# A change to a kernel

A Trainium2 kernel in Tile. Each change is traced through the code before it is run; then its result is given, and at the end why.

## The inputs

From the reference program:

~~~python
D_MODEL = 1024
BATCH = 1
SEQ = 256
DEPTH = 1
POOL_WIDTH = D_MODEL // 2
POOL_WINDOWS = (2, 4, 8, 16)
POOL_GROUPS = len(POOL_WINDOWS)
POOL_GROUP_DIM = POOL_WIDTH // POOL_GROUPS
HEAD_DIM = 64
ATTN_WIDTH = D_MODEL - POOL_WIDTH
ATTN_HEADS = ATTN_WIDTH // HEAD_DIM
MIX_WIDTH = POOL_WIDTH + ATTN_WIDTH
MOBA_BLOCK = 256
MOBA_TOPK = 3
Q_CHUNK = 128
ROPE_THETA = 10000.0
MEM_LEN = 256
XATTN_HEADS = 4
XATTN_HEAD_DIM = D_MODEL // XATTN_HEADS
D_FF = 2816
CONV_WIDTH = 3
EPS = 1e-6
GRID_W = 64
CTX_LEN = 256
N_HEADS = 6
QK_NOPE_DIM = 128
QK_ROPE_DIM = 64
V_HEAD_DIM = 128
Q_LORA_RANK = 384
KV_LORA_RANK = 256
MLA_WIDTH = N_HEADS * V_HEAD_DIM
FOURIER_GROUPS = 4
FOURIER_GROUP_DIM = 64
FOURIER_WIDTH = FOURIER_GROUPS * FOURIER_GROUP_DIM
MIX_WIDTH_2 = MLA_WIDTH + FOURIER_WIDTH
IN_PROJ_WIDTH = FOURIER_WIDTH + Q_LORA_RANK + KV_LORA_RANK + QK_ROPE_DIM
ROPE_BASE = 10000.0
Q_BLOCK = 128
N_EXPERTS = 32
TOP_K = 4
D_FF_2 = 1024
SWIGLU_LIMIT = 7.0
RMS_EPS = 1e-6
def setup_inputs(seed=0):
    out = dict(first_inputs(seed))
    for name, value in second_inputs(seed + 1).items():
        if name != "x":
            out[name + "_2"] = value
    return out
def setup_inputs(seed=0):
    import zlib
    import numpy as np
    out = dict(_drawn_inputs(seed))
    spreads = {}
    factors = {'q_norm_g': 2.785,
     'norm_xattn_g': 3.32,
     'xq_norm_g': 3.2,
     'conv_b': 4.195,
     'b_mod_2': 2.775,
     'norm_attn_pre_2': 3.139,
     'norm_attn_post_2': 3.244,
     'norm_ffn_post_2': 5.172,
     'norm_q_lat_2': 7.01,
     'norm_kv_lat_2': 5.187,
     'b_router_2': 3.148,
     'b_gate_2': 8.0,
     'b_up_2': 8.0,
     'b_down_2': 8.0}
    for name, (base, spread) in spreads.items():
        noise = np.random.default_rng([zlib.crc32(name.encode()), seed]).standard_normal(out[name].shape)
        drawn = base * np.exp(spread * noise) if base else spread * noise
        out[name] = __import__('jax').numpy.asarray(drawn.astype(out[name].dtype))
    for name, factor in factors.items():
        out[name] = (out[name] * factor).astype(out[name].dtype)
    return out
~~~

## The kernel

This version passes the check below. Parts that the changes do not touch are left out, as marked.

~~~python
from contextlib import ExitStack
import numpy as np
import concourse.bass as bass
import concourse.tile as tile
from concourse import mybir
from concourse._compat import with_exitstack
F32 = mybir.dt.float32
F32R = mybir.dt.float32r
BF16 = mybir.dt.bfloat16
I32 = mybir.dt.int32
U32 = mybir.dt.uint32
AF = mybir.ActivationFunctionType
# ... lines 13 to 17 left out
P = 128
T = 256
D = 1024
KD = D // P
DFF = 2816
NFF = DFF // P
NE = 32
SLOTS = 64
# ... lines 26 to 129 left out
for _k, _w in CHUNKS.items():
    CHUNK_AT[_k] = _o
# ... lines 132 to 138 stand in the diff
    flat = np.empty((WTOT,), np.float32)
    def put(key, a):
        a = np.ascontiguousarray(a).reshape(-1)
        assert a.size == P * CHUNKS[key], (key, a.shape)
        flat[CHUNK_AT[key]:CHUNK_AT[key] + a.size] = a
    def groups(name, w, order):
        v = w.reshape(2, 4, P, -1, 512)
        for g, src in enumerate(order):
            for h in range(2):
# ... lines 148 to 154 stand in the diff
    for j in range(4):
        c = np.arange(256 * j, 256 * j + 256)
        cols("w_out", i["w_out"][0], j, c)
        cols("w_xo", i["w_xo"][0], j, c)
    for j in range(NFF):
# ... lines 160 to 195 left out
class Program:
    def __init__(self):
        self.items = []
        self.filler = []
    def do(self, fn, *w):
        self.items.append((fn, w))
    def later(self, fn, *w):
        self.filler.append((fn, w))
    def fill(self, n):
        self.items += self.filler[:n]
        del self.filler[:n]
@with_exitstack
def network(ctx: ExitStack, tc: tile.TileContext, A, stage=99, dbg=None):
# ... lines 209 to 211 left out
    keep = ctx.enter_context(tc.tile_pool(name="keep", bufs=1, side="left"))
    small = ctx.enter_context(tc.tile_pool(name="small", bufs=2, side="left"))
    ring = [ctx.enter_context(tc.tile_pool(name="ringA", bufs=RING_A, side="left"))]
    def new(pool, shape, dt=F32, *, name, tag=None, bufs=None):
        kw = {}
        if bufs is not None:
            kw["bufs"] = bufs
        return pool.tile(shape, dt, name=name, tag=tag or name, **kw)
    pools = {}
    def open_pool(name, **kw):
        def fn():
            pools[name] = tc.alloc_tile_pool(name=name, bufs=2, reuse_waits="tile", **kw)
        return fn
    def close_pool(name):
        def fn():
            pools.pop(name).release()
        return fn
    def here(shape, dt=F32, **kw):
        return new(pools["stage"], shape, dt, **kw)
# ... lines 231 to 235 left out
    def V(name, j=0):
        return vec[:, VEC[name] + j:VEC[name] + j + 1]
    ident = C("ident", P)
# ... lines 239 to 257 left out
    def split(hi, lo, src, scale=None):
        if scale is None:
            nc.scalar.activation(hi, src, AF.Copy)
            nc.vector.tensor_tensor(lo, src, hi.bitcast(F32), op=ALU.subtract)
        else:
            nc.scalar.activation(hi, src, AF.Identity, scale=scale)
            nc.vector.scalar_tensor_tensor(lo, src, scale, hi.bitcast(F32), op0=ALU.mult, op1=ALU.subtract)
# ... lines 265 to 271 stand in the diff
    con["conA"] = new(keep, [P, NCON["conA"]], name="conA", tag="k8a")
    nc.scalar.dma_start(xT, A["xT"])
    nc.gpsimd.dma_start(vec, A["vec"])
    nc.gpsimd.dma_start(con["con"], A["con"])
    nc.gpsimd.dma_start(con["conA"], A["conA"])
    def bcast(name, n):
        t = new(keep, [P, n], name=name)
        nc.gpsimd.dma_start(t, bass.AP(tensor=A[name].tensor, offset=A[name].offset, ap=[[0, P], [1, n]]))
# ... lines 280 to 285 stand in the diff
    nc.gpsimd.memset(wf, 0.0)
    for g in range(4):
        o = 64 * (g % 2)
        nc.gpsimd.dma_start(wf[o:o + 64, g // 2, o:o + 64], A["w_fourier"][g])
    rows = new(keep, [P, 4, 512], name="rows", tag="k8b")
# ... lines 291 to 297 left out
    order = []
    where = {}
    def load_chunk(i):
        key = order[i]
# ... lines 302 to 305 left out
        W[key] = [w, None, None]
    def convert_chunk(i):
        key = order[i]
        if key[0][0] == "w_mod":
            return
        n = CHUNKS[key[0]]
        w = W[key][0]
        wh = new(pools["base"], [P, 2048], F32R, name="wh", bufs=HL)
        wl = new(pools["base"], [P, 2048], F32R, name="wl", bufs=HL)
        for o in range(0, n, 1024):
            e = min(n, o + 1024)
            split(wh[:, o:e], wl[:, o:e], w[:, o:e])
        W[key][1:] = [wh, wl]
    def emit():
        for n, (fn, w) in enumerate(prog.items):
            for key in w:
                where[key] = len(order)
# ... lines 323 to 337 stand in the diff
        nc.tensor.matmul(o, sl, mh, start=False, stop=stop, **kw)
    def mm_tok(o, ah, al, t, k, wh, wl, start, stop):
        a, b = ah[:, k, t * P:(t + 1) * P], al[:, k, t * P:(t + 1) * P]
        nc.tensor.matmul(o, a, wh, start=start, stop=False)
        nc.tensor.matmul(o, b, wh, start=False, stop=False)
        nc.tensor.matmul(o, a, wl, start=False, stop=stop)
    def groups(name, n_groups, acts, nk, n, ps_tag, done, width=512, how="do", tag=()):
        per = -(-nk // 2) if nk > 4 else nk
        def piece(g, h, halves):
# ... lines 347 to 363 stand in the diff
            for h in range(halves):
                yield piece(g, h, halves), g, h
    def tmp512(tag, bufs):
        return new(pools["base"], [P, 512], name=tag, bufs=bufs)
    def sumsq_col(src, name):
        acc = tmp512("sqacc", 1)
        for j in range(4):
            sq = tmp512("hsq", 3) if j else acc
            nc.scalar.activation(sq, src[:, 2 * j:2 * j + 2].rearrange("p a b -> p (a b)"), AF.Square)
            if j:
                nc.vector.tensor_tensor(acc, acc, sq, op=ALU.add)
        a2 = new(pools["base"], [P, T], name="sqsum", bufs=1)
# ... lines 376 to 382 stand in the diff
        nc.vector.tensor_copy(s, ps[:, 0:2])
        r0 = rms_scale(s, D, 2, name)
        r = new(keep, [P, 2], name="R_" + name)
# ... lines 386 to 397 stand in the diff
        h = new(pools["base"], [P, KD, T], F32R, name="ah")
        l = new(pools["base"], [P, KD, T], F32R, name="al")
        S[name] = (h, l)
# ... lines 401 to 406 left out
        ps = bank(tag)
# ... lines 408 to 410 left out
    def prep():
# ... lines 412 to 418 left out
        for i in range(2):
            for t in range(2):
                nc.vector.tensor_tensor(rope[:, i, t, 0], C("rope_c", 64, 64 * t), qkg[:, i], op=ALU.mult)
                for a in range(2):
                    nc.vector.tensor_tensor(rope[:, i, t, 1, 32 * a:32 * a + 32],
                                            C("rope_s", 32, 64 * t + 32 * a),
# ... lines 425 to 430 stand in the diff
        S["R0sq"] = r2
        prep()
    prog.do(open_pool("stage", side="right"))
    prog.do(lambda: start())
    def head_norm(ps, R, R2, t, nh, dh, dst):
# ... lines 436 to 440 left out
        nc.vector.tensor_scalar(a, s, R2[:, t:t + 1], 1.0 / dh, op0=ALU.mult, op1=ALU.mult)
        nc.vector.tensor_scalar(a, a, EPS, None, op0=ALU.add)
        y = rsqrt(a, nh, "h")
        nc.vector.tensor_scalar(y, y, R[:, t:t + 1], None, op0=ALU.mult)
# ... lines 445 to 460 stand in the diff
                                    rope[:, g, t, 1, 32 * a:32 * a + 32][:, None, :].to_broadcast([P, 8, 32]),
                                    op=ALU.mult)
        nc.vector.tensor_tensor(r3, r3, b, op=ALU.add)
        S["rot", g, t] = rot
    def in_trans(g):
        for t in range(2):
            ps = transposes(S.pop(("rot", g, t)), range(4))
            dst = (S["qT"], S["kT"])[g]
# ... lines 469 to 476 stand in the diff
        for i in range(2):
            hp = 2 * hq + i
            for j in range(2):
                r = slice(64 * j, 64 * j + 64)
                nc.tensor.matmul(bs[j][:, i * 256:i * 256 + W_], S["qT"][r, hp, t * P:(t + 1) * P],
# ... lines 482 to 516 left out
        ps = bank("a")
# ... lines 518 to 525 left out
                    nc.tensor.matmul(dst, S["v1"][:, kt, (2 * hp + j) * 64:(2 * hp + j) * 64 + 64], a,
                                     start=kt == 0, stop=kt == 1)
# ... lines 528 to 530 left out
    def pool_a(i):
        if i == 0:
            acts("mix1")
        ps = bank("m")
        for j in range(2):
            g = 2 * i + j
            for kt in range(2):
                nc.tensor.matmul(ps[:, j * 256 + kt * P:(j + 1) * 256], S["u1"][:, kt, g * P:(g + 1) * P],
                                 C("band", 256 - kt * P, g * 384 + kt * 256), start=kt == 0, stop=kt == 1)
        b = here([P, 2, T], name="pooled")
        nc.scalar.activation(b, ps.rearrange("p (a b) -> p a b", a=2), AF.Copy)
        S["pooled", i] = b
    def pool_b(i):
        b = S.pop(("pooled", i))
        ps = bank("m")
        h, l = S["mix1"]
        for j in range(2):
            g = 2 * i + j
            nc.tensor.matmul(ps[:, j * 256:(j + 1) * 256], S["poolw"][:, g], b[:, j], start=True, stop=True)
            split(h[:, g], l[:, g], ps[:, j * 256:(j + 1) * 256], V("pool_s", g))
    modT = new(keep, [P, 3, 16, 2], name="modT")
    def mod_step(r, k):
        def fn(w):
# ... lines 554 to 560 stand in the diff
                                 start=k == 0, stop=k == 7)
            if k == 7:
                m = tmp512("mrow", 2)
                nc.vector.tensor_tensor(m, ps, rows[:, r], op=ALU.add)
                S["mrow", r] = m
        return fn
    def mod_cols(r):
        m = S["mrow", r]
        ps = transposes(m, range(4))
# ... lines 570 to 603 left out
    def head_trans(key, g, dst, gname):
        dst = S[dst]
        for t in range(2):
            ps = transposes(S.pop((key, g, t)), range(4))
            p4 = ps.rearrange("p (h d t) -> p h d t", h=2, d=2)
            d4 = dst[:, 4 * g:4 * g + 4, t * P:(t + 1) * P].rearrange("p (h d) t -> p h d t", h=2)
            for dt in range(2):
                nc.scalar.activation(d4[:, :, dt], p4[:, :, dt], AF.Identity, scale=V(gname, dt))
# ... lines 612 to 633 stand in the diff
    prog.do(lambda: pv1(1))
    prog.do(close_pool("stage"))
    prog.do(open_pool("stage", side="right"))
    prog.do(lambda: mem_load())
    def add_out(name, key, src, nxt, gname, stat):
        def piece(j):
            def fn(w):
# ... lines 641 to 644 left out
                wh = w[1].rearrange("p (k n) -> p k n", k=KD)
                wl = w[2].rearrange("p (k n) -> p k n", k=KD)
                ps = bank("a")
                for i in range(2):
                    o = ps[:, i * 256:(i + 1) * 256]
# ... lines 650 to 660 stand in the diff
        acc = S[stat, "acc"]
        if j == 0:
            nc.scalar.activation(acc, xs, AF.Square)
        else:
            sq = tmp512("hsq", 3)
# ... lines 666 to 672 left out
    def end_stat(stat):
        acc = S.pop((stat, "acc"))
        a2 = new(pools["base"], [P, T], name="sqsum", bufs=1)
        nc.vector.tensor_tensor(a2, acc[:, :T], acc[:, T:], op=ALU.add)
        S[stat] = col_stat(a2, stat)
        r2 = new(keep, [P, 2], name=stat + "sq")
        nc.vector.tensor_tensor(r2, S[stat], S[stat], op=ALU.mult)
        S[stat + "sq"] = r2
# ... lines 681 to 683 left out
    def xq_done(g, t, ps):
        qn = here([P, 512], name="kn", bufs=4)
# ... lines 686 to 688 left out
        ps = bank("a")
# ... lines 690 to 702 left out
        ps = transposes(p.rearrange("p a b -> p (a b)"), range(4))
        nc.scalar.activation(S["ptx", g][:, :, :, t * P:(t + 1) * P],
                             ps.rearrange("p (a b t) -> p a b t", a=2, b=2), AF.Copy)
    def xpv(g):
# ... lines 707 to 710 left out
        for i in range(2):
# ... lines 712 to 718 left out
            split(h[:, 2 * hd:2 * hd + 2].rearrange("p a b -> p (a b)"),
                  l[:, 2 * hd:2 * hd + 2].rearrange("p a b -> p (a b)"), ps)
# ... lines 721 to 726 stand in the diff
    prog.do(xq[3][0], (("w_xq", 1, 1), 0))
    for fn, g, h in xm[:3]:
# ... lines 729 to 732 left out
    for fn, g, h in xm[3:5]:
# ... lines 734 to 742 left out
    prog.do(lambda: xscores(1, 0))
    prog.do(xm[7][0], (("w_xkv", 3, 1), 0))
    prog.do(lambda: xscores(1, 1))
    prog.do(lambda: xpv(0))
    prog.fill(4)
    prog.do(lambda: xtrans(1, 0))
    prog.do(lambda: xtrans(1, 1))
    prog.fill(2)
    prog.do(lambda: xpv(1))
    prog.do(close_pool("stage"))
    prog.do(open_pool("stage", side="right"))
    add_out("w_xo", "w_xo", "att2", "x2", "ffn_g", "R2")
    def ffn_start():
        S["Rb"] = rows_bcast(S["R2"], "R2")
        S["pads"] = []
        for i in range(2):
            pad = here([P, 2, T + 2], name="pad%d" % i, bufs=1)
            S["pads"].append(pad)
            nc.vector.memset(pad[:, :, 0:2], 0.0)
    def up(j):
        def fn(w):
            h, l = S["x2"]
            wh = w[1].rearrange("p (k n) -> p k n", k=KD)
            wl = w[2].rearrange("p (k n) -> p k n", k=KD)
            ps = bank("m")
            for i in range(2):
                for k in range(KD):
# ... lines 770 to 796 stand in the diff
                S["acc"] = [bank("a") for _ in range(4)]
            acc = S["acc"]
            wh = w[1].rearrange("p (k n) -> p k n", k=2)
# ... lines 800 to 833 stand in the diff
        h, l = acts(name)
        Rb = rows_bcast(R, name)
        for k in range(KD):
            tf = tmp512("hsq", 3)
            t, f = tf[:, :T], tf[:, T:]
            nc.vector.tensor_tensor(t, src[:, k], Rb, op=ALU.mult)
            nc.scalar.activation(f, t, AF.Identity, bias=modT[:, 0, k, s:s + 1], scale=A1[:, s, k:k + 1])
            split(h[:, k], l[:, k], f)
    def ctx_start():
# ... lines 843 to 850 stand in the diff
        nc.scalar.activation(sq[:, :n], ps[:, :n], AF.Square, accum_out=s)
        r = rms_scale(s, n, 1, name)
        y = here([P, n], name="lat%d" % n, bufs=2)
        nc.scalar.activation(y, ps[:, :n], AF.Identity, scale=r)
        return y
    def kv_done(side):
        def done(g, t, ps):
            S["kvl", side, t] = latent(ps, 256, t, "kv")
            kr = here([P, 2, 2, 32], name="kr")
            if side:
                for i in range(2):
                    nc.vector.tensor_copy(kr[:, i].rearrange("p a b -> p (a b)"), ps[:, 256:320])
            else:
                rotate(ps[:, 256:320].rearrange("p (h a b) -> p h a b", h=1, a=2), t, kr[:, 0:1], 1)
                nc.vector.tensor_copy(kr[:, 1], kr[:, 0])
            S["kr", side, t] = kr
        return done
    def rotate(src, t, dst, nh):
        co = C("ax_c", 32, 32 * t)[:, None, :].to_broadcast([P, nh, 32])
        si = C("ax_s", 32, 32 * t)[:, None, :].to_broadcast([P, nh, 32])
        tmp = tmp512("hsq", 3)[:, :64 * nh].rearrange("p (h a b) -> p h a b", h=nh, a=2)
# ... lines 872 to 874 left out
        nc.vector.tensor_tensor(tmp[:, :, 1], src[:, :, 0], si, op=ALU.mult)
# ... lines 876 to 883 stand in the diff
            for i in range(2):
                nc.tensor.transpose(ps[:, i * P:(i + 1) * P], y[:, i * P:(i + 1) * P], ident)
            nc.tensor.transpose(ps[:, 256:384], S.pop(("kr", side, t)).rearrange("p a b c -> p (a b c)"), ident)
            for i in range(2):
                split(h[:, i, t * P:(t + 1) * P], l[:, i, t * P:(t + 1) * P], ps[:, i * P:(i + 1) * P], V("kvl_g", i))
            nc.scalar.activation(S["krT"][:, side * 256 + t * P:side * 256 + (t + 1) * P], ps[:, 256:384], AF.Copy)
        S["kv", side] = (h, l)
    def kv_up_k(side):
        def fn(w):
            h, l = S["kv", side]
# ... lines 894 to 900 stand in the diff
                        mm3(ps[:, j * 256:(j + 1) * 256], wh[:, k, hd * P:(hd + 1) * P], wl[:, k, hd * P:(hd + 1) * P],
                            h[:, k], l[:, k], k == 0, k == 1)
                nc.scalar.activation(S["knT"][:, 2 * i:2 * i + 2, side * 256:side * 256 + 256],
                                     ps.rearrange("p (a b) -> p a b", a=2), AF.Copy)
        return fn
    def kv_up_v(side):
        def fn(w):
            h, l = S.pop(("kv", side))
            wh = w[1][:, :1536].rearrange("p (k n) -> p k n", k=2)
# ... lines 910 to 933 stand in the diff
    def q_done(g, t, ps):
        S["ql", t] = latent(ps, 384, t, "q")
    for fn, g, h in groups("in2_q", 1, "x3", KD, 384, "a", q_done):
        prog.do(fn, (("in2_q", h), 0))
    prog.do(lambda: kv_trans(0))
    def four_in(w):
        h, l = S["x3"]
        wh = w[1].rearrange("p (k n) -> p k n", k=KD)
        wl = w[2].rearrange("p (k n) -> p k n", k=KD)
# ... lines 943 to 959 left out
    def q_rope(w):
        h, l = S["q"]
        wh = w[1][:, :1152].rearrange("p (k n) -> p k n", k=3)
        wl = w[2][:, :1152].rearrange("p (k n) -> p k n", k=3)
# ... lines 964 to 970 left out
    def q_nope(i):
        def fn(w):
            h, l = S["q"]
            wh = w[1][:, :1152].rearrange("p (k n) -> p k n", k=3)
            wl = w[2][:, :1152].rearrange("p (k n) -> p k n", k=3)
            for j in range(3):
                ps = bank("a")
                for k in range(3):
                    mm3(ps[:, :256], wh[:, k, j * P:(j + 1) * P], wl[:, k, j * P:(j + 1) * P], h[:, k], l[:, k],
                        k == 0, k == 2)
                nc.scalar.activation(S["qnT"][:, 3 * i + j], ps[:, :256], AF.Copy)
# ... lines 982 to 991 left out
    def mscores(hp, t):
        bs = [bank("a"), bank("a")]
# ... lines 994 to 997 left out
            nc.tensor.matmul(bs[j], S["qrT"][r, hp, t * P:(t + 1) * P], S["krT"][r, :], start=False, stop=True)
# ... lines 999 to 1014 left out
    def mpv(hp):
        pt = [S.pop(("ptm", 2 * hp + j)) for j in range(2)]
        ps = bank("a")
        for j in range(2):
            hd = 2 * hp + j
            for kt in range(4):
                nc.tensor.matmul(ps[:, j * 256:(j + 1) * 256], S["v2"][:, kt, hd * P:(hd + 1) * P], pt[j][:, kt],
                                 start=kt == 0, stop=kt == 3)
        h, l = S["mix2"]
# ... lines 1024 to 1030 stand in the diff
        nc.scalar.activation(f, ps, AF.Copy)
# ... lines 1032 to 1038 stand in the diff
        nc.scalar.activation(g, ps[:, :T], AF.Copy)
# ... lines 1040 to 1046 stand in the diff
    def x3_tok(i):
        t, half = divmod(i, 2)
# ... lines 1049 to 1055 stand in the diff
    prog.do(close_pool("stage"))
    prog.do(open_pool("stage", side="right"))
# ... lines 1058 to 1093 left out
        nc.scalar.activation(sq, ps, AF.Square, accum_out=ssq[:, t, g:g + 1])
# ... lines 1095 to 1109 left out
    for fn, g, h in groups("w_out2", 2, "mix2", KD, 512, "a", mix_done):
# ... lines 1111 to 1116 left out
    nc.vector.scalar_tensor_tensor(A2, modT[:, 2, 0:8, 0], 1.0, vec[:, VEC["ffnpre_g"]:VEC["ffnpre_g"] + 8],
                                   op0=ALU.add, op1=ALU.mult)
    sh2 = modT[:, 1, 8:16, 0]
    mw = ctx.enter_context(tc.tile_pool(name="mw", bufs=2, side="right", reuse_waits="tile"))
    ring.append(ctx.enter_context(tc.tile_pool(name="ringB", bufs=RING_B, side="left", reuse_waits="tile")))
# ... lines 1122 to 1131 stand in the diff
    NB1, NB2 = RING_A, RING_B
    def load_to(n):
        while state["n"] < min(n, len(seq)):
# ... lines 1135 to 1148 left out
    G = new(mw, [P, 2, P], name="G", bufs=1)
# ... lines 1150 to 1155 left out
    for t in range(2):
        hT = new(mw, [P, KD, P], name="hT", tag="xs2")
        for half in range(2):
# ... lines 1159 to 1161 left out
            for k in range(4):
                j = 4 * half + k
                nc.scalar.activation(hT[:, j], ps[:, k * P:(k + 1) * P], AF.Identity, bias=sh2[:, j:j + 1],
                                     scale=A2[:, j:j + 1])
# ... lines 1166 to 1202 left out
    def init_y():
        gt = new(mw, [NE, T], name="gt", bufs=1)
        bdn = new(mw, [NE, D], name="bdn", tag="xs2")
        nc.gpsimd.dma_start(bdn, A["b_down"])
        ps = pbank("d", 2)
        for t in range(2):
            nc.tensor.transpose(ps[:, t * P:(t + 1) * P], G[:, t], ident)
        nc.scalar.activation(gt, ps[:NE, :T], AF.Copy)
        for t in range(2):
            for h in range(2):
                ps = pbank("y", 2)
                nc.tensor.matmul(ps, gt[:, t * P:(t + 1) * P], bdn[:, 512 * h:512 * h + 512], start=True, stop=True)
                nc.vector.tensor_copy(y[:, t, 512 * h:512 * h + 512], ps)
    def select(es, b):
        n = len(es)
        sel = new(mw, [P, 2, n, SLOTS], name="sel%d" % n)
# ... lines 1219 to 1222 left out
        xs = new(mw, [P, KD, n * SLOTS], name="xs%d" % n, bufs=n)
        per = 512 // (n * SLOTS)
        for q in range(KD // per):
            ps = pbank("y", 2)
            for i in range(per):
                j = q * per + i
                for t in range(2):
                    nc.tensor.matmul(ps[:, i * n * SLOTS:(i + 1) * n * SLOTS], xn[:, t, j * P:(j + 1) * P],
                                     sel[:, t].rearrange("p a b -> p (a b)"), start=t == 0, stop=t == 1)
            for i in range(per):
                j = q * per + i
# ... lines 1234 to 1249 stand in the diff
        for m in range(2):
            ps = pbank("g", 3)
# ... lines 1252 to 1262 left out
            if m == 0:
                g = new(mw, [P, 512], name="hg", tag="h", bufs=4)
                nc.vector.tensor_scalar(g, ps, 7.0, None, op0=ALU.min)
                s = new(mw, [P, 512], name="hs", tag="h", bufs=4)
                nc.scalar.activation(s, g, AF.Sigmoid, scale=1.702)
                nc.vector.tensor_tensor(g, g, s, op=ALU.mult)
        u = new(mw, [P, 512], name="hu", tag="h", bufs=4)
# ... lines 1270 to 1276 stand in the diff
            nc.tensor.transpose(ps[:, q * P:(q + 1) * P], a[:, q:512:4], ident)
        nc.scalar.activation(aT, ps.rearrange("p (a b) -> p a b", a=4), AF.Copy)
        po = pbank("d", 2)
        for c in range(4):
            w = chunk[e, 2, c]
# ... lines 1282 to 1323 stand in the diff
        r2 = rms_scale(s2, D, 1, "y")
        nc.vector.scalar_tensor_tensor(y[:, t], y[:, t], r2, gates[:, 1], op0=ALU.mult, op1=ALU.mult)
        nc.vector.tensor_tensor(y[:, t], y[:, t], x4[:, t], op=ALU.add)
# ... lines 1327 to 1356 left out
def kernel(**inputs):
# ... lines 1358 to 1362 left out
    A = {k: nc.dram_tensor(k + "_dram", v.shape, mybir.dt.from_np(v.dtype), kind="ExternalInput").ap()
         for k, v in arrays.items()}
    A["out"] = nc.dram_tensor("out_dram", (T, D), F32, kind="ExternalOutput").ap()
# ... lines 1366 to 1369 left out
~~~

## The check

Each version is built for the chip and then run in the instruction-level simulator with its race detector on. The run must end, and the outputs must be finite and agree with the reference within bounds. A version can fail by a data race, a semaphore race, a deadlock, NaN or inf, wrong values, a read of memory that it has not written, or a refusal by the build. The simulator fills memory that was never written with NaN and refuses most reads of bytes that still belong to an earlier tile. Tile gives a tile its slot at its first write; tiles of one tag take their slots in the order in which the code first writes them, while other ready work may be reordered; a deadlock over slots is found when the kernel is built.

## Change 1, to the kernel above

~~~diff
--- before.py
+++ after.py
@@ -132,7 +132,7 @@
     _o += P * _w
 WTOT = _o
 RING_A = 4
-RING_B = 11
+RING_B = 9
 HL = 2
 MOD_PERM = np.arange(D).reshape(P, KD).T.reshape(-1)
 def pack_weights(i):
@@ -148,7 +148,7 @@
                 put((name, g, h), v[h, :, :, src, :].transpose(1, 0, 2))
     def cols(name, w, j, c):
         put((name, j), w.reshape(KD, P, -1)[:, :, c].transpose(1, 0, 2))
-    groups("w_in", i["w_in"][0], (1, 2, 3, 0))
+    groups("w_in", i["w_in"][0], (1, 0, 2, 3))
     groups("w_xq", i["w_xq"][0], (0, 1))
     groups("w_xkv", i["w_xkv"][0], (0, 1, 2, 3))
     groups("w_out2", i["w_out_2"][0], (0, 1))
@@ -265,7 +265,7 @@
     open_pool("base", side="right")()
     open_pool("psum", space=bass.MemoryType.PSUM)()
     def bank(tag):
-        return new(pools["psum"], [P, 512], name="ps_" + tag, tag=tag, bufs={"a": 4, "m": 2, "f": 2}[tag])
+        return new(pools["psum"], [P, 512], name="ps_" + tag, tag=tag, bufs={"a": 4, "m": 2, "f": 1, "g": 1}[tag])
     prog = Program()
     S = {}
     W = {}
@@ -280,6 +280,11 @@
         return t
     qkg = bcast("qkg", 128).rearrange("p (a b) -> p a b", a=2)
     brt = bcast("b_router", NE)
+    wrt = new(keep, [P, KD, NE], name="wrt")
+    bexp = new(keep, [P, 512], name="bexp")
+    def late_loads():
+        nc.gpsimd.dma_start(wrt, A["w_router"])
+        nc.gpsimd.dma_start(bexp, A["b_exp"])
     cT = new(keep, [P, 8, 32], name="cT")
     nc.gpsimd.dma_start(cT, A["cT"])
     wf = new(keep, [P, 2, P], name="wf")
@@ -323,15 +328,22 @@
                 order.append(key)
         nl = nv = 0
         for fn, w in prog.items:
-            last = where[w[-1]] if w else None
-            if last is not None:
-                while nl < min(len(order), last + RING_A):
+            after = None
+            if w:
+                at = where[w[-1]]
+                while nl < min(len(order), at + RING_A):
                     load_chunk(nl)
                     nl += 1
-                while nv < min(len(order), last + HL):
+                while nv <= at:
                     convert_chunk(nv)
                     nv += 1
-            fn(*[W.pop(k) for k in w])
+            after = fn(*[W.pop(k) for k in w])
+            if w:
+                while nv < min(len(order), at + 1 + HL) and nv < nl:
+                    convert_chunk(nv)
+                    nv += 1
+            if callable(after):
+                after()
     def mm3(o, sh, sl, mh, ml, start, stop, **kw):
         nc.tensor.matmul(o, sh, mh, start=start, stop=False, **kw)
         nc.tensor.matmul(o, sh, ml, start=False, stop=False, **kw)
@@ -347,17 +359,18 @@
             def fn(w):
                 ah, al = S[acts]
                 if h == 0:
-                    S[name, g] = [bank(ps_tag), bank(ps_tag)]
+                    S[name, g] = [bank(ps_tag[0]), bank(ps_tag[-1])]
                 wh = w[1][:, :per * n].rearrange("p (k n) -> p k n", n=n)
                 wl = w[2][:, :per * n].rearrange("p (k n) -> p k n", n=n)
-                for k in range(per):
+                todo = [(k, t) for k in range(per) for t in range(2)]
+                if h == halves - 1:
+                    todo.sort(key=lambda x: x[1])
+                for k, t in todo:
                     kk = h * per + k
-                    for t in range(2):
-                        mm_tok(S[name, g][t][:, :n], ah, al, t, kk, wh[:, k], wl[:, k], kk == 0, kk == nk - 1)
+                    mm_tok(S[name, g][t][:, :n], ah, al, t, kk, wh[:, k], wl[:, k], kk == 0, kk == nk - 1)
                 if h == halves - 1:
-                    for t in range(2):
-                        done(g, t, S[name, g][t])
-                    del S[name, g]
+                    bs = S.pop((name, g))
+                    return lambda: [done(g, t, bs[t]) for t in range(2)]
             return fn
         halves = nk // per
         for g in range(n_groups):
@@ -376,7 +389,7 @@
         nc.vector.tensor_tensor(a2, acc[:, :T], acc[:, T:], op=ALU.add)
         return col_stat(a2, name)
     def col_stat(acc, name):
-        ps = bank("m")
+        ps = bank("f")
         for t in range(2):
             nc.tensor.matmul(ps[:, t:t + 1], acc[:, t * P:(t + 1) * P], C("ones", 1), start=True, stop=True)
         s = new(small, [P, 2], name="cs_s")
@@ -386,12 +399,12 @@
         nc.vector.tensor_copy(r, r0)
         return r
     def rows_bcast(r, name):
-        ps = bank("m")
+        ps = bank("f")
         for t in range(2):
             rb = new(pools["base"], [P, P], name="rb")
             nc.vector.tensor_scalar(rb, C("ones", P), r[:, t:t + 1], None, op0=ALU.mult)
             nc.tensor.matmul(ps[:, t * P:(t + 1) * P], rb, ident, start=True, stop=True)
-        b = here([P, T], name="Rb", bufs=1)
+        b = here([P, T], name="Rb_" + name, bufs=1)
         nc.scalar.activation(b, ps[:, :T], AF.Copy)
         return b
     def acts(name):
@@ -425,6 +438,7 @@
                                             qkg[:, i, 32 - 32 * a:64 - 32 * a], op=ALU.mult)
     def start():
         split_in("x", xT, "mix_g")
+    def start_stat():
         S["R0"] = sumsq_col(xT, "x0")
         r2 = new(keep, [P, 2], name="R0sq")
         nc.vector.tensor_tensor(r2, S["R0"], S["R0"], op=ALU.mult)
@@ -445,16 +459,17 @@
         nc.vector.tensor_tensor(dst.rearrange("p (h d) -> p h d", h=nh), ps.rearrange("p (h d) -> p h d", h=nh),
                                 y[:, :, None].to_broadcast([P, nh, dh]), op=ALU.mult)
     def in_done(g, t, ps):
-        if g >= 2:
-            nc.scalar.activation((S["v1"], S["u1"])[g - 2][:, t], ps, AF.Identity, scale=S["R0"][:, t:t + 1])
+        if g in (1, 3):
+            nc.scalar.activation(S["u1" if g == 1 else "v1"][:, t], ps, AF.Identity, scale=S["R0"][:, t:t + 1])
             return
+        g //= 2
         rope = S["rope"]
-        qn = here([P, 512], name="qn")
+        qn = here([P, 512], name="qn", bufs=1)
         head_norm(ps, S["R0"], S["R0sq"], t, 8, 64, qn)
         q3 = qn.rearrange("p (h d) -> p h d", h=8)
         rot = here([P, 512], name="rot", bufs=4)
         r3 = rot.rearrange("p (h d) -> p h d", h=8)
-        b = here([P, 8, 64], name="rotb")
+        b = here([P, 8, 64], name="rotb", bufs=1)
         nc.vector.tensor_tensor(r3, q3, rope[:, g, t, 0][:, None, :].to_broadcast([P, 8, 64]), op=ALU.mult)
         for a in range(2):
             nc.vector.tensor_tensor(b[:, :, 32 * a:32 * a + 32], q3[:, :, 32 - 32 * a:64 - 32 * a],
@@ -469,8 +484,16 @@
             nc.scalar.activation(dst[:, :, t * P:(t + 1) * P], ps.rearrange("p (a b) -> p a b", a=4), AF.Copy)
     for fn, g, h in groups("w_in", 4, "x", KD, 512, "a", in_done):
         prog.do(fn, (("w_in", g, h), 0))
-        if h == 0 and g >= 2:
-            prog.do(lambda g=g: in_trans(g - 2))
+        if g == 0 and h == 0:
+            prog.do(lambda: start_stat())
+        if g == 2 and h == 0:
+            prog.do(lambda: in_trans(0))
+            prog.do(lambda: pool_a(0))
+        if g == 3 and h == 0:
+            prog.do(lambda: pool_a(1))
+            prog.do(lambda: pool_b(0))
+    prog.do(lambda: pool_b(1))
+    prog.do(lambda: in_trans(1))
     def scores1(hq, t):
         W_ = P * (t + 1)
         bs = [bank("a"), bank("a")]
@@ -554,7 +577,7 @@
             if r == 0 and k == 0:
                 nc.scalar.activation(cT, cT, AF.Silu)
             if k == 0:
-                S["mod"] = bank("f")
+                S["mod"] = bank("g")
             ps = S["mod"]
             for g in range(4):
                 nc.tensor.matmul(ps[32 * g:32 * g + 32, :], cT[:, k, :], w[0][:, 512 * g:512 * g + 512],
@@ -612,22 +635,18 @@
     for r in range(3):
         for k in range(8):
             prog.later(mod_step(r, k), (("w_mod", r, k), 0))
-            if r and k == 2:
-                prog.later(lambda r=r: mod_cols(r - 1))
+            if r == 2 and k == 2:
+                prog.later(lambda: mod_cols(1))
     prog.later(lambda: mod_cols(2))
     prog.do(lambda: scores1(0, 1))
     prog.do(lambda: scores1(0, 0))
-    prog.do(lambda: pool_a(0))
-    prog.do(lambda: pool_a(1))
-    prog.fill(2)
+    prog.fill(4)
     prog.do(lambda: trans1(0, 1))
     prog.do(lambda: scores1(1, 1))
     prog.do(lambda: trans1(0, 0))
     prog.do(lambda: scores1(1, 0))
-    prog.do(lambda: pool_b(0))
-    prog.do(lambda: pool_b(1))
     prog.do(lambda: pv1(0))
-    prog.fill(1)
+    prog.fill(2)
     prog.do(lambda: trans1(1, 1))
     prog.do(lambda: trans1(1, 0))
     prog.fill(1)
@@ -650,11 +669,10 @@
                     for k in range(KD):
                         mm3(o, wh[:, k, i * P:(i + 1) * P], wl[:, k, i * P:(i + 1) * P], h[:, k], l[:, k],
                             k == 0, k == KD - 1)
-                residual(ps, j, nxt, gname, stat)
+                return lambda: residual(ps, j, nxt, gname, stat)
             return fn
         for j in range(4):
             prog.do(piece(j), ((key, j), 0))
-        prog.do(lambda: end_stat(stat))
     def residual(ps, j, nxt, gname, stat):
         xs = xT[:, 2 * j:2 * j + 2].rearrange("p a b -> p (a b)")
         nc.vector.tensor_tensor(xs, xs, ps, op=ALU.add)
@@ -721,6 +739,7 @@
     xq = list(groups("w_xq", 2, "x1", KD, 512, "a", xq_done))
     xm = list(groups("w_xkv", 4, "mem", KD, 512, "a", mem_done))
     prog.do(xq[0][0], (("w_xq", 0, 0), 0))
+    prog.do(lambda: end_stat("R1"))
     prog.do(lambda: mem_start())
     prog.do(xq[1][0], (("w_xq", 0, 1), 0))
     prog.do(xq[2][0], (("w_xq", 1, 0), 0))
@@ -770,27 +789,32 @@
                     mm3(ps[:, i * 256:(i + 1) * 256], wh[:, k, i * P:(i + 1) * P], wl[:, k, i * P:(i + 1) * P],
                         h[:, k], l[:, k], k == 0, k == KD - 1)
             if j == 0:
-                ffn_start()
-            u = S["pads"][j % 2]
-            nc.vector.tensor_tensor(u[:, :, 2:], ps.rearrange("p (a b) -> p a b", a=2),
-                                    S["Rb"][:, None, :].to_broadcast([P, 2, T]), op=ALU.mult)
-            c = here([P, 2, T], name="cv")
-            for i in range(2):
-                n = j + NFF * i
-                nc.scalar.activation(c[:, i], u[:, i, 2:], AF.Identity, bias=V("cb", n), scale=V("cw2", n))
-                nc.vector.scalar_tensor_tensor(c[:, i], u[:, i, 1:T + 1], V("cw1", n), c[:, i],
-                                               op0=ALU.mult, op1=ALU.add)
-                nc.vector.scalar_tensor_tensor(c[:, i], u[:, i, 0:T], V("cw0", n), c[:, i],
-                                               op0=ALU.mult, op1=ALU.add)
-            sg = here([P, T], name="sg")
-            nc.scalar.activation(sg, c[:, 0], AF.Silu)
-            a = here([P, T], name="ga")
-            nc.vector.tensor_tensor(a, sg, c[:, 1], op=ALU.mult)
-            gh = here([P, T], F32R, name="gh", bufs=4)
-            gl = here([P, T], F32R, name="gl", bufs=4)
-            split(gh, gl, a)
-            S["g", j] = (gh, gl)
+                S["up0"] = ps
+                return lambda: end_stat("R2")
+            if j == 1:
+                return lambda: (ffn_start(), up_done(0, S.pop("up0")), up_done(1, ps))
+            return lambda: up_done(j, ps)
         return fn
+    def up_done(j, ps):
+        u = S["pads"][j % 2]
+        nc.vector.tensor_tensor(u[:, :, 2:], ps.rearrange("p (a b) -> p a b", a=2),
+                                S["Rb"][:, None, :].to_broadcast([P, 2, T]), op=ALU.mult)
+        c = here([P, 2, T], name="cv")
+        for i in range(2):
+            n = j + NFF * i
+            nc.scalar.activation(c[:, i], u[:, i, 2:], AF.Identity, bias=V("cb", n), scale=V("cw2", n))
+            nc.vector.scalar_tensor_tensor(c[:, i], u[:, i, 1:T + 1], V("cw1", n), c[:, i],
+                                           op0=ALU.mult, op1=ALU.add)
+            nc.vector.scalar_tensor_tensor(c[:, i], u[:, i, 0:T], V("cw0", n), c[:, i],
+                                           op0=ALU.mult, op1=ALU.add)
+        sg = here([P, T], name="sg")
+        nc.scalar.activation(sg, c[:, 0], AF.Silu)
+        a = here([P, T], name="ga")
+        nc.vector.tensor_tensor(a, sg, c[:, 1], op=ALU.mult)
+        gh = here([P, T], F32R, name="gh", bufs=4)
+        gl = here([P, T], F32R, name="gl", bufs=4)
+        split(gh, gl, a)
+        S["g", j] = (gh, gl)
     def down(j):
         def fn(w):
             if j == 0:
@@ -800,34 +824,27 @@
             wl = w[2].rearrange("p (k n) -> p k n", k=2)
             lastj = j == NFF // 2 - 1
             gs = [S.pop(("g", 2 * j + kk)) for kk in range(2)]
-            if lastj:
-                S["R3", "acc"] = tmp512("sqacc", 1)
             loop = [(kk, n) for kk in range(2) for n in range(8)]
             if lastj:
-                loop = [(kk, n) for n in range(8) for kk in range(2)]
+                loop.sort(key=lambda x: x[1])
+                S["R3", "acc"] = tmp512("sqacc", 1)
             for kk, n in loop:
                 mm3(acc[n // 2][:, (n % 2) * 256:(n % 2) * 256 + 256], wh[:, kk, n * P:(n + 1) * P],
                     wl[:, kk, n * P:(n + 1) * P], gs[kk][0], gs[kk][1],
                     j == 0 and kk == 0 and n % 2 == 0, lastj and kk == 1, skip_group_check=True)
-                if lastj and kk == 1 and n % 2:
-                    residual(acc[n // 2], n // 2, None, None, "R3")
+            if lastj:
+                return lambda: [residual(acc[n], n, None, None, "R3") for n in range(4)]
         return fn
-    for j in range(NFF):
-        prog.do(up(j), (("w_up", j), 0))
-        if j >= 2 and j % 2 == 0:
-            prog.do(down(j // 2 - 1), (("w_down", j // 2 - 1), 0))
-    prog.do(down(NFF // 2 - 1), (("w_down", NFF // 2 - 1), 0))
     A1 = new(keep, [P, 2, 8], name="A1")
     def ctx_load():
+        S["ctxT"] = here([P, KD, T], name="ctxT", bufs=1)
+        nc.gpsimd.dma_start(S["ctxT"], A["ctxT"])
+    def mla_new():
         con["conM"] = new(keep, [P, NCON["conM"]], name="conM", tag="k8a")
         nc.gpsimd.dma_start(con["conM"], A["conM"])
-        S["ctxT"] = here([P, KD, T], name="ctxT", bufs=1)
-        nc.gpsimd.dma_start(S["ctxT"], A["ctxT"])
-        mla = pools["mla"]
-        S["knT"] = new(mla, [P, 6, 512], name="knT", bufs=1)
-        S["krT"] = new(mla, [P, 512], name="krT", bufs=1)
-        S["v2"] = new(mla, [P, 4, 768], name="v2", bufs=1)
-        S["qrT"] = new(mla, [P, 3, T], name="qrT", bufs=1)
+        S["knT"] = new(pools["mla"], [P, 6, 512], name="knT", bufs=1)
+        S["v2"] = new(pools["mla"], [P, 4, 768], name="v2", bufs=1)
+        S["qrT"] = new(pools["mla"], [P, 3, T], name="qrT", bufs=1)
         qu = new(keep, [P, 8, T], name="qu", tag="k8b")
         S["qnT"], S["u2"] = qu[:, 0:6], qu[:, 6:8]
     def modulated(name, src, R, s):
@@ -843,8 +860,9 @@
         for s in range(2):
             nc.vector.scalar_tensor_tensor(A1[:, s], modT[:, 0, 8:16, s], 1.0, vec[:, VEC["pre_g"]:VEC["pre_g"] + 8],
                                            op0=ALU.add, op1=ALU.mult)
-        R = sumsq_col(S["ctxT"], "ctx")
-        modulated("ctx", S.pop("ctxT"), R, 1)
+        modulated("ctx", S.pop("ctxT"), S["Rc"], 1)
+    def ctx_stat():
+        S["Rc"] = sumsq_col(S["ctxT"], "ctx")
     def latent(ps, n, t, name):
         sq = tmp512("hsq", 3)
         s = new(small, [P, 1], name="lat_s")
@@ -876,8 +894,13 @@
         nc.vector.tensor_tensor(dst[:, :, 0], dst[:, :, 0], tmp[:, :, 0], op=ALU.subtract)
         nc.vector.tensor_tensor(dst[:, :, 1], dst[:, :, 1], tmp[:, :, 1], op=ALU.add)
     def kv_trans(side):
-        h = here([P, 2, T], F32R, name="kvh", bufs=1)
-        l = here([P, 2, T], F32R, name="kvl", bufs=1)
+        if side:
+            h = new(keep, [P, 2, T], F32R, name="kvh")
+            l = new(keep, [P, 2, T], F32R, name="kvl")
+            S["krT"] = new(keep, [P, 512], name="krT")
+        else:
+            h = here([P, 2, T], F32R, name="kvh", bufs=1)
+            l = here([P, 2, T], F32R, name="kvl", bufs=1)
         for t in range(2):
             ps = bank("f" if side else "m")
             y = S.pop(("kvl", side, t))
@@ -894,7 +917,7 @@
             wh = w[1][:, :1536].rearrange("p (k n) -> p k n", k=2)
             wl = w[2][:, :1536].rearrange("p (k n) -> p k n", k=2)
             for i in range(3):
-                ps = bank("f" if side else "a")
+                ps = bank("a")
                 for j in range(2):
                     hd = 2 * i + j
                     for k in range(2):
@@ -910,24 +933,43 @@
             wl = w[2][:, :1536].rearrange("p (k n) -> p k n", k=2)
             for t in range(2):
                 for c in range(2):
-                    ps = bank("f" if side else "a")
+                    ps = bank("a")
                     for k in range(2):
                         mm_tok(ps[:, :384], h, l, t, k, wh[:, k, c * 384:(c + 1) * 384],
                                wl[:, k, c * 384:(c + 1) * 384], k == 0, k == 1)
                     nc.scalar.activation(S["v2"][:, 2 * side + t, c * 384:(c + 1) * 384], ps[:, :384], AF.Copy)
         return fn
+    later = prog.filler
+    n0 = [i for i, x in enumerate(later) if x[1] and x[1][0][0] == ("w_mod", 0, 7)][0] + 1 if any(
+        x[1] and x[1][0][0] == ("w_mod", 0, 7) for x in later) else 0
+    rest = later[n0:]
+    del later[n0:]
+    prog.later(lambda: mod_cols(0))
+    prog.later(lambda: ctx_stat())
     prog.later(lambda: ctx_start())
-    for fn, g, h in groups("in2_kv", 1, "ctx", KD, 320, "f", kv_done(1)):
+    for fn, g, h in groups("in2_kv", 1, "ctx", KD, 320, "fg", kv_done(1)):
         prog.later(fn, (("in2_kv", h), 1))
     prog.later(lambda: kv_trans(1))
-    prog.later(kv_up_k(1), (("kv_up", 0), 1))
-    prog.later(kv_up_v(1), (("kv_up", 1), 1))
+    later += rest
+    prog.do(lambda: ctx_load())
+    prog.do(late_loads)
+    for j in range(NFF):
+        prog.do(up(j), (("w_up", j), 0))
+        prog.fill(1)
+        if j >= 2 and j % 2 == 0:
+            prog.do(down(j // 2 - 1), (("w_down", j // 2 - 1), 0))
+        if j > 2:
+            prog.fill(1)
+    prog.fill(len(later) - 2)
+    prog.do(down(NFF // 2 - 1), (("w_down", NFF // 2 - 1), 0))
+    prog.fill(len(later))
+    prog.do(lambda: end_stat("R3"))
     prog.do(close_pool("stage"))
     prog.do(open_pool("mla", side="right"))
     prog.do(open_pool("stage", side="right"))
-    prog.do(lambda: ctx_load())
-    prog.do(lambda: end_stat("R3"))
-    prog.fill(len(prog.filler))
+    prog.do(lambda: mla_new())
+    prog.do(kv_up_k(1), (("kv_up", 0), 1))
+    prog.do(kv_up_v(1), (("kv_up", 1), 1))
     prog.do(lambda: modulated("x3", xT, S["R3"], 0))
     for fn, g, h in groups("in2_kv", 1, "x3", KD, 320, "a", kv_done(0)):
         prog.do(fn, (("in2_kv", h), 0))
@@ -1024,7 +1066,7 @@
         split(h[:, 2 * hp:2 * hp + 2].rearrange("p a b -> p (a b)"),
               l[:, 2 * hp:2 * hp + 2].rearrange("p a b -> p (a b)"), ps)
     def four_a(i):
-        ps = bank("f")
+        ps = bank("fg"[i])
         for kt in range(2):
             nc.tensor.matmul(ps, S["u2"][:, kt, i * P:(i + 1) * P], C("dft", 512, 512 * kt), start=kt == 0, stop=kt == 1)
         f = here([P, 512], name="fa")
@@ -1032,7 +1074,7 @@
         S["fa", i] = f
     def four_b(i):
         f = S.pop(("fa", i))
-        ps = bank("f")
+        ps = bank("fg"[i])
         nc.tensor.matmul(ps[:, :T], C("cc", P), f[:, :T], start=True, stop=False)
         nc.tensor.matmul(ps[:, :T], C("sc", P), f[:, T:], start=False, stop=True)
         g = here([P, T], name="fb", bufs=1)
@@ -1040,7 +1082,7 @@
         S["fb", i] = g
     def four_c(i):
         g = S.pop(("fb", i))
-        ps = bank("f")
+        ps = bank("fg"[i])
         nc.tensor.matmul(ps[:, :T], wf[:, i], g, start=True, stop=True)
         h, l = S["mix2"]
         split(h[:, 6 + i], l[:, 6 + i], ps[:, :T])
@@ -1049,7 +1091,7 @@
         if i == 0:
             S["x4"] = new(keep, [P, 2, D], name="x4", tag="k8a")
         x3 = S["x4"]
-        ps = bank("f")
+        ps = bank("fg"[i % 2])
         for k in range(4):
             nc.tensor.transpose(ps[:, k * P:(k + 1) * P], xT[:, 4 * half + k, t * P:(t + 1) * P], ident)
         nc.vector.tensor_copy(x3[:, t, 512 * half:512 * half + 512], ps)
@@ -1122,10 +1164,6 @@
     pm = ctx.enter_context(tc.tile_pool(name="pm", bufs=1, space=bass.MemoryType.PSUM, reuse_waits="tile"))
     def pbank(tag, bufs, cols=512):
         return new(pm, [P, cols], name="p_" + tag, tag=tag, bufs=bufs)
-    wrt = new(mw, [P, KD, NE], name="wrt", bufs=1)
-    nc.gpsimd.dma_start(wrt, A["w_router"])
-    bexp = new(mw, [P, 512], name="bexp", bufs=1)
-    nc.gpsimd.dma_start(bexp, A["b_exp"])
     seq = [(e, m, c) for e in range(NE) for m in range(3) for c in range(4)]
     chunk = {}
     state = {"n": 0}
@@ -1234,16 +1272,19 @@
                 nc.scalar.activation(xs[:, j], ps[:, i * n * SLOTS:(i + 1) * n * SLOTS], AF.Identity,
                                      bias=sh2[:, j:j + 1], scale=A2[:, j:j + 1])
         return sel, xs
-    def spread(sel, i, e):
-        gp = new(mw, [P, 2, 2, SLOTS], name="gp")
-        for t in range(2):
-            nc.vector.tensor_scalar(gp[:, t], sel[:, t, i][:, None, :].to_broadcast([P, 2, SLOTS]),
-                                    G[:, t, e:e + 1], None, op0=ALU.mult)
-        ps = pbank("t", 1)
-        for t in range(2):
-            nc.tensor.transpose(ps[:, t * P:(t + 1) * P], gp[:, t].rearrange("p a b -> p (a b)"), ident)
-        gt = new(mw, [P, T], name="gpt")
-        nc.vector.tensor_copy(gt, ps[:, :T])
+    def spread(sel, es, tag):
+        gt = new(mw, [P, 2, T], name=tag, bufs=2 if tag == "gpt" else 1)
+        n = len(es)
+        for o in range(2 if n == 2 else 1):
+            gp = new(mw, [P, 2, 2, SLOTS], name="gp")
+            for t in range(2):
+                for h in range(2):
+                    i = (h + o) % n
+                    nc.vector.tensor_scalar(gp[:, t, h], sel[:, t, i], G[:, t, es[i]:es[i] + 1], None, op0=ALU.mult)
+            ps = pbank("t", 1)
+            for t in range(2):
+                nc.tensor.transpose(ps[:, t * P:(t + 1) * P], gp[:, t].rearrange("p a b -> p (a b)"), ident)
+            nc.vector.tensor_copy(gt[:, o], ps[:, :T])
         return gt
     def hidden(e, xs, i):
         res = []
@@ -1270,7 +1311,7 @@
         nc.vector.tensor_scalar(u, res[1], 7.0, -7.0, op0=ALU.min, op1=ALU.max)
         nc.vector.scalar_tensor_tensor(g, u, 1.0, g, op0=ALU.add, op1=ALU.mult)
         return g
-    def project(e, a):
+    def project(e, a, swap=0):
         ps = pbank("t", 1)
         aT = new(mw, [P, 4, P], name="aT")
         for q in range(4):
@@ -1282,42 +1323,60 @@
             for jj in range(2):
                 s = aT[:, 2 * (c % 2) + jj, 64 * (c // 2):64 * (c // 2) + 64]
                 for h in range(2):
-                    nc.tensor.matmul(po[64 * h:64 * h + 64, :], s, w[:, jj, 512 * h:512 * h + 512],
+                    o = 512 * (h ^ swap)
+                    nc.tensor.matmul(po[64 * h:64 * h + 64, :], s, w[:, jj, o:o + 512],
                                      start=c == 0 and jj == 0, stop=c == 3 and jj == 1)
-        z = new(mw, [P, 512], name="z")
-        nc.scalar.activation(z, po, AF.Copy)
-        return z
-    def scatter(z, gt):
+        return po
+    def add_y(gt, z):
         for t in range(2):
-            pair = [pbank("y", 2), pbank("y", 2)]
+            for h in range(2):
+                ps = pbank("y", 2)
+                nc.tensor.matmul(ps, gt[:, h, t * P:(t + 1) * P], z[:, h], start=True, stop=True)
+                c = slice(512 * h, 512 * h + 512)
+                nc.vector.tensor_tensor(y[:, t, c], y[:, t, c], ps, op=ALU.add)
+    def extra(e, b):
+        sel, xs = select([e], b)
+        gt = spread(sel, [e], "gx")
+        a = hidden(e, xs, 0)
+        z = new(mw, [P, 512], name="zx", bufs=1)
+        nc.scalar.activation(z, project(e, a), AF.Copy)
+        for t in range(2):
             for h in range(2):
                 r = slice(64 * h, 64 * h + 64)
-                nc.tensor.matmul(pair[h], gt[r, t * P:(t + 1) * P], z[r, :], start=True, stop=True)
-            for h in range(2):
+                ps = pbank("y", 2)
+                nc.tensor.matmul(ps, gt[r, 0, t * P:(t + 1) * P], z[r, :], start=True, stop=True)
                 c = slice(512 * h, 512 * h + 512)
-                nc.vector.tensor_tensor(y[:, t, c], y[:, t, c], pair[h], op=ALU.add)
-    def extra(e, b):
-        sel, xs = select([e], b)
-        gt = spread(sel, 0, e)
-        scatter(project(e, hidden(e, xs, 0)), gt)
+                nc.vector.tensor_tensor(y[:, t, c], y[:, t, c], ps, op=ALU.add)
     pair = select([0, 1], 0)
-    init_y()
     waiting = None
     for e in range(NE):
-        load_to((e + 1) * 12 + NB1 + NB2 - 12)
+        load_to(e * 12 + NB1 + NB2)
+        odd = e % 2
         sel, xs = pair
-        a = hidden(e, xs, e % 2)
-        if waiting is not None:
-            scatter(*waiting)
-        gt = spread(sel, e % 2, e)
-        if e % 2 == 1 and e + 1 < NE:
+        a = hidden(e, xs, odd)
+        if e == 0:
+            init_y()
+        if not odd:
+            if waiting is not None:
+                add_y(*waiting)
+            z = new(mw, [P, 2, 512], name="z")
+            gt = spread(sel, [e, e + 1], "gpt")
+        elif e + 1 < NE:
             pair = select([e + 1, e + 2], 0)
-        waiting = (project(e, a), gt)
+        po = project(e, a, odd)
+        for h in range(2):
+            r = slice(64 * h, 64 * h + 64)
+            nc.scalar.activation(z[r, h ^ odd], po[r, :], AF.Copy)
+        waiting = (gt, z)
         c = nc.values_load(cnt[0:1, e:e + 1], engines=[PE, ACT, DVE], min_val=0, max_val=T,
                            skip_runtime_bounds_check_because="a count of the tokens")
         with tc.If(c > SLOTS):
             extra(e, 1)
-    scatter(*waiting)
+            with tc.If(c > 2 * SLOTS):
+                extra(e, 2)
+                with tc.If(c > 3 * SLOTS):
+                    extra(e, 3)
+    add_y(*waiting)
     for t in range(2):
         s2 = new(small, [P, 1], name="lat_s")
         nc.scalar.activation(xn[:, t], y[:, t], AF.Square, accum_out=s2)
~~~

### Trace

1. Hunks in order.
- `RING_B` 11 to 9; `w_in` group order becomes (1,0,2,3).
- PSUM tag `f` goes from 2 banks to 1, and a new tag `g` has 1.
- `wrt` and `bexp` move from `mw` to `keep`, loaded by `late_loads`.
- `emit` converts two chunks after the item and runs a returned closure after that.
- `groups` accepts two tags, sorts its last half by `t` and defers `done`.
- `col_stat` and `rows_bcast` use bank `f`; the `Rb` tags are split by name.
- `start_stat`, `in_done`, `in_trans`, `pool_a` and `pool_b` are reordered.
- `mod_step` uses `g`, and the fill counts change.
- `up`/`up_done`, `down` and `end_stat` are deferred.
- Context K/V work moves into the FFN; `kvh`, `kvl` and `krT` of side 1 go to `keep`.
- The Fourier and `x3_tok` banks become `"fg"[...]`.
- MoE: paired `spread`, swapped `project`, `add_y`, nested `tc.If`.

2. `w_in`. The old order gave g = q, k, v, u. The new one gives g0=src1 (q), g1=src0 (u), g2=src2 (k), g3=src3 (v). `in_done` sends g1 to `u1` and g3 to `v1`, and `g //= 2` maps 0 to 0 and 2 to 1. `in_trans(0)` and `pool_a(0)` follow (g2,h0), after q and u are done. `start_stat` runs after (g0,h0), and the first `done` needing `R0` and `rope` is at (g0,h1). The names agree.

3. `emit`, `wh`/`wl` with 2 slots. Item 0: chunks 0..3 load, chunk 0 converts, the item runs, chunks 1 and 2 convert; chunk 2 takes chunk 0's slot, whose matmuls are already written. Item 1: chunk 4 loads into chunk 0's ring slot, which was read by its conversion; then chunk 3 converts after the item. The last items are bounded by `len(order)` and `nv < nl`. A `w_mod` chunk is never converted, and its slot frees when its own item reads it, before chunk at+4 is loaded. No cycle.

4. `todo.sort` by `t`: each `t` has its own bank, k stays ascending, and only `kk == 0` starts. In `down`, the stable sort gives (0,n),(1,n), as the old last loop did. Accumulation is unchanged.

5. Does deferring `up(0)` starve tag `m`? `up(0)` keeps one `m` bank and `up(1)` takes the other; `end_stat("R2")` and `ffn_start` use `f`, and then `up_done(0)` and `up_done(1)` free both. A filler between them has one `m` to pass through. `gh` has 4 slots; at most g(j-2), g(j-1), g(j) live before `down`. Closed.

6. Filler list. `later` is the same list object as `prog.filler`, and `del` and `+=` act in place. `fill(-2)` on an empty list does nothing. With row 0 already consumed, n0 = 0 and the inserted six come first: `mod_cols(0)`, `ctx_stat`, `ctx_start`, kv h0, kv h1, `kv_trans(1)`. Trips: j=0 `mod_cols(0)`; j=1 `ctx_stat`; j=2 `ctx_start`; j=3 both kv halves; j=4 `kv_trans(1)`. `A1` reads modT row 0 after `mod_cols(0)`. `ctxT` is loaded before `up(0)`. `Rb_ctx` is separate from the live `Rb_R2`.

7. Can the kv group meet a held `g` bank? `S["mod"]` holds `g` from k=0 to k=7, so kv needs a row boundary. The printed fills before the FFN are 4+2+1+4+2 = 13; sixteen would be a boundary. Lines 729 to 732 and 734 to 742 are left out and may hold more fills, so the sum cannot be formed. A mid-row stop would be a slot deadlock. This stays an open risk.

8. Tag `a` is full from `down(0)` on (4 banks). Context fillers use `f` and `g`, and `kv_up_k(1)`, now on `a`, comes after `down(10)`. `mod_cols(1)` and `mod_cols(2)` use the default tag of `transposes`, whose line is left out; if that tag were `a` they could not get a bank. Not decided by the printed lines.

9. `sqacc` has one slot: the R2 accumulator is read by `end_stat` in `up(0)`, `ctx_stat` uses it at j=1, R3 at the last `down`. `ah`/`al` have two slots: x2 stays live, ctx takes the other, x3 comes after both. `rows` (tag k8b) is last read by mod row 2, all drained before `mla_new` allocates `qu`. `conA` gives way to `conM` there too; side 1 of `kv_done` does not call `rotate`, so `ax_c` is not read early. `krT` is created in `kv_trans(1)`, ahead of `kv_trans(0)`.

10. Space in the MoE phase, bytes per partition. `keep`: wrt 1024 + bexp 2048 + kvh 2048 + kvl 2048 + krT 2048 = +9216. `mw`: -3072 for wrt/bexp, gpt +2048, gx +2048, z +4096, zx +2048 = +7168. Sum +16384. The ring gives back 2 chunks × 8192 = 16384. Net zero. The MLA phase, in its first `stage` pool: +9216 - 2048 (krT) - 8192 (ctxT) = -1024. The first stage: +9216 - 2048 (qn) - 2048 (rotb) = +5120, total not formable.

11. Ring in MoE: 4+9 = 13 slots for 12 chunks per expert. `load_to(12e+13)` brings in chunk 12e+12, whose slot was chunk 12e-1, of the preceding expert. e=0: 13 loads, all free. e=31 is capped by `len(seq)`.

12. Pairing, e=0: po rows 0-63 hold the low columns of expert 0, rows 64-127 the high; they go to z[0:64,0] and z[64:128,1]. e=1, swap=1: rows 0-63 hold the high columns of expert 1, to z[0:64,1]; rows 64-127 the low, to z[64:128,0]. `spread`: gt[:,0] rows are [0;1], gt[:,1] rows are [1;0]. `add_y` h=0 pairs [0;1] with z[:,0]=[low 0; low 1]; h=1 pairs [1;0] with z[:,1]=[high 1; high 0]. All four quarters of z are written before `add_y` at e=2, and the final call comes after e=31. Partitions match in every copy.

13. `extra`: n=1 writes only gt[:,0] and reads `gt[r, 0, ...]`. `init_y` runs at e=0 before any `extra` or `add_y`. `bdn` takes the second `xs2` slot after the first pair, and `select([2,3])` follows at e=1. The nested branches only cover counts above 128, and need `select` with b=2 and 3, whose lines are partly left out.

14. PSUM: a4+m2+f1+g1 = 8 banks. `four_a` to `four_c` and `x3_tok` take one bank at a time.

15. Weighing. The printed lines show no certain fault; values, slots and bytes balance, the last exactly in the MoE phase. The riskiest new access is the kv group's `g` bank beside the mod accumulation, with the `transposes` tag next; either would be a deadlock at build. The added three early fills fit a tuning to a row boundary, though no printed line proves it. For the rest, `mod_cols(0)` before `ctx_start` closes the new order. The forecast is a pass.

Verdict before the run: it passes the check (chance of passing: 68 in 100).

### Result

The version deadlocked.

~~~text
DeadlockException: Deadlock detected!
Tile ps_g_2772 (needed by I-2776, InstMatmult from kernel.py::353) is waiting for a slot of tag 'g' of pool 'psum' (bufs=1); all of that tag's slots are held by ps_g_1944.
Tile wh_2797 (needed by I-2799, InstActivation from kernel.py::260) is waiting for a slot of tag 'wh' (without tag= or offset=, a tile's tag is its name) of pool 'base' (bufs=2); all of that tag's slots are held by wh_2690, wh_2747.
Tile w_2965 (needed by I-2966, InstDMACopy from kernel.py::310) is waiting for a slot of tag 'w' (without tag= or offset=, a tile's tag is its name) of pool 'ringA' (bufs=4); all of that tag's slots are held by w_2696, w_2769, w_2803, w_2877.
If the tiles on a line above must be live at the same time, raise bufs= for their tag or give some of them another tag.
  line 1425, in kernel: with tile.TileContext(nc) as tc:
~~~

## Trying a fix

Step 7 found this: waiting ps_g_2772 is the context K/V group's t=1 bank (I-2776, its fourth matmul), and ps_g_1944 the open mod row's. `n0` respects only row 0's end, so the insertion must follow whichever row is open. The wh and w lines only queue behind.

~~~diff
--- before.py
+++ after.py
@@ -941,6 +941,5 @@
         return fn
     later = prog.filler
-    n0 = [i for i, x in enumerate(later) if x[1] and x[1][0][0] == ("w_mod", 0, 7)][0] + 1 if any(
-        x[1] and x[1][0][0] == ("w_mod", 0, 7) for x in later) else 0
+    n0 = next((i + 1 for i, x in enumerate(later) if x[1] and x[1][0][0][2] == 7), 0)
     rest = later[n0:]
     del later[n0:]
~~~

The open row now reaches k=7, and its `mrow` add frees `g`, before the context group asks for it. At most 24 fillers remain against 41 printed trips, so all drain before the last `down`. `mod_cols(0)` now may follow `down(0)`; if the left-out default tag of `transposes` is `a`, that deadlocks, though `mod_cols(2)` carried this risk already. Space totals and the left-out part of `select` remain the other risks. A pass is likelier than not. Chance of passing: 69 in 100.

The patched version passed the check.

The pass confirms the cause and cures the fault: the open row ends before the context group asks for `g`. It was not run on a chip. It gives up the early start of the context items, which now wait for the rest of that row; at a row boundary the patched `n0` would hold them back a whole row. Stopping the earlier `prog.fill` counts at a boundary, with the old `n0`, is another place to mend. Which step of which row was open is not printed, since lines 729 to 732 and 734 to 742 may hold more fills; the message shows only that a row still held `g`.

## Why change 1 failed

A slot of a tag must come free before its next tile can have it, and where each engine's order is fixed, as by `tc.manual_schedule()` in this kernel, a release queued behind the waiting group on its engine never comes; the deadlock message names exactly this pair. Before the change the context items were queued behind `prog.later(lambda: mod_cols(2))`, so every row had been read for the last time when they asked for a bank.

On a chip. The build stops while the instructions are being ordered, so no program exists and nothing reaches a chip.

The trace in hindsight. Step 7 reached the place and the count of 13, then set it aside: "so the sum cannot be formed". Step 15 turned this into support for a pass: "The added three early fills fit a tuning to a row boundary". No printed number supports that. Thirteen is five past the boundary at 8 and three short of 16, and step 7 named no line that closes the risk. Step 15's "values, slots and bytes balance" was false for the one slot of `g`.

Step 6 listed only the six inserted items and did not follow `later += rest`. Doing so shows that, wherever the fills stop inside row 1 or row 2, the remaining steps of that row stand behind both kv halves, with `S["mod"]` still open.

Step 8's second suspicion, the bank tag of `transposes`, also applies to the patched version, where `mod_cols(2)` still runs after `down(0)` has taken all four `a` banks. It built, so this was no deadlock.

To carry over. When a change inserts work into a queue of deferred steps that hold a tile across several items, and the inserted work asks for a tile of the same tag, check that a slot of that tag is free at the place of the insertion, or comes free through steps that stand before the inserted work.
